# A change to a kernel

A Trainium2 kernel in Tile. Each change is traced through the code before it is run; then its result is given, and at the end why.

## The inputs

From the reference program:

~~~python
D_MODEL = 1024
BATCH = 1
SEQ = 2048
DEPTH = 1
DEC_BATCH = 8
DEC_SEQ = 16
PAST_LEN = 2048
CHUNK = 64
N_META = 16
A_HEADS = 8
A_HEAD_DIM = 64
A_WIDTH = A_HEADS * A_HEAD_DIM
A_DECAY_LORA = 64
A_AAA_LORA = 64
A_GATE_LORA = 128
A_COLS = 3 * A_WIDTH + A_DECAY_LORA + A_AAA_LORA + A_GATE_LORA
B_HEADS = 4
B_HEAD_DIM = 128
B_WIDTH = B_HEADS * B_HEAD_DIM
B_CONV = 4
B_COLS = 4 * B_WIDTH + 2 * B_HEADS
D_MIX = A_WIDTH + B_WIDTH
D_IN = A_COLS + B_COLS
D_FF = 2816
FFN_CONV = 3
RMS_EPS = 1e-6
GN_EPS = 64e-5
kernel_name = "hymba_rwkv7_mlstm_convffn_stream_step"
_first_inputs = setup_inputs
_narrow_inputs = setup_inputs
~~~

The reference program's inputs, by name, type and shape:

~~~text
x_prompt: float32 [1, 2048, 1024]
x_sample: float32 [8, 16, 1024]
state_rwkv_shift: float32 [1, 8, 1792]
state_rwkv_wkv: float32 [1, 8, 8, 64, 64]
state_mlstm_conv: float32 [1, 8, 3, 1024]
state_mlstm_C: float32 [1, 8, 4, 128, 128]
state_mlstm_n: float32 [1, 8, 4, 128]
state_mlstm_m: float32 [1, 8, 4]
state_ffn_conv: float32 [1, 8, 2, 2816]
meta_tokens: float32 [16, 1024]
norm_mix: float32 [1, 1024]
w_in: float32 [1, 1024, 3848]
a_mu: float32 [1, 1792]
a_w0: float32 [1, 512]
a_w2: float32 [1, 64, 512]
a_a0: float32 [1, 512]
a_a2: float32 [1, 64, 512]
a_g2: float32 [1, 128, 512]
a_k_k: float32 [1, 512]
a_k_a: float32 [1, 512]
a_r_k: float32 [1, 512]
a_ln_w: float32 [1, 512]
a_ln_b: float32 [1, 512]
b_conv_w: float32 [1, 4, 1024]
b_conv_b: float32 [1, 1024]
b_i_bias: float32 [1, 4]
b_f_bias: float32 [1, 4]
b_hn_w: float32 [1, 512]
w_out: float32 [1, 1024, 1024]
norm_ffn: float32 [1, 1024]
w_up: float32 [1, 1024, 5632]
ffn_conv_w: float32 [1, 3, 2816]
ffn_conv_b: float32 [1, 2816]
w_down: float32 [1, 2816, 1024]
norm_final: float32 [1024]
~~~

## The kernel

This version passes the check below. Parts that the changes do not touch are left out, as marked.

~~~python
import math
from contextlib import ExitStack
import numpy as np
import concourse.bass as bass
import concourse.tile as tile
from concourse import mybir
from concourse._compat import with_exitstack
F32 = mybir.dt.float32
F32R = mybir.dt.float32r
AF = mybir.ActivationFunctionType
ALU = mybir.AluOpType
PSUM = bass.MemoryType.PSUM
DRAM = bass.MemoryType.DRAM
D = 1024
KD = D // 128
NS, LS = 8, 16
NSAMP = NS * LS
NMETA = 16
SEQ = 2048
NT = NSAMP + NMETA + SEQ
PAD = 48
N0 = 272
NW = 384
SEGS = [(0, N0)] + [(N0 + i * NW, NW) for i in range(5)]
GROUPS = [[0, 1], [2, 3], [4, 5]]
FF = 2816
NFF = FF // 128
CHUNKS = [(0, 5), (5, 10), (10, 14), (14, 18), (18, 22)]
EPS = 1e-6
GN_EPS = 64e-5
NEG = -1.0e30
DK = 128 ** -0.5
CDEC = -0.5 * math.exp(-0.5)
def staggered(segs, lag):
    return [(t - i * lag, g) for t in range(KD + lag * (len(segs) - 1)) for i, g in enumerate(segs) if 0 <= t - i * lag < KD]
PAR = {}
_o = 0
# ... lines 38 to 41 left out
NPAR = _o
CT_R, CT_K, CT_V, CT_WA, CT_G, CT_Q2, CT_K2, CT_V2, CT_O2, CT_GATE = 0, 4, 8, 12, 13, 14, 18, 22, 26, 30
def consts():
    c = {}
    p = np.arange(128)
    s, t = p % 64, np.arange(64)
    c["ident"] = np.eye(128)
    c["id64"] = (s[:, None] == t[None]).astype(float)
    st, inc = (s[:, None] < t[None]), (s[:, None] <= t[None])
    blk = (s[:, None] // 16 == t[None] // 16)
    c["msk"] = np.concatenate([st, inc, st & blk, inc & blk], 1)
    lev = []
    for l in (4, 5):
        m = 1 << l
        lev.append((s[:, None] // (2 * m) == t[None] // (2 * m)) & ((s[:, None] // m) % 2 == 0) & ((t[None] // m) % 2 == 1))
    c["lev"] = np.concatenate(lev, 1)
    j = np.arange(128)
    ok = p[:, None] <= j[None]
    oks = ok & (p[:, None] // 16 == j[None] // 16)
    c["mm"] = np.concatenate([np.where(ok, 0.0, NEG), np.where(oks, 0.0, NEG)], 1)
    c["seq8"] = (p[:, None] // 16 == np.arange(8)[None])
    c["seq4"] = (s[:, None] // 16 == np.arange(4)[None])
    c["blk"] = (p[:, None] // 64 == j[None] // 64)
    c["one"] = np.ones((128, 1))
    c["id16"] = np.broadcast_to(np.eye(16).reshape(1, 256), (128, 256))
    off, o = {}, 0
    arrs = []
    for k, v in c.items():
        v = np.ascontiguousarray(v, dtype=np.float32)
        off[k] = (o, v.shape[1])
        o += v.shape[1]
        arrs.append(v)
    return np.concatenate(arrs, 1), off
CONST, COFF = consts()
@with_exitstack
def trunk_kernel(ctx: ExitStack, tc: tile.TileContext, A):
    nc = tc.nc
    V, S, G, T = nc.vector, nc.scalar, nc.gpsimd, nc.tensor
    cp = ctx.enter_context(tc.tile_pool(name="cp", bufs=1))
    dr = ctx.enter_context(tc.tile_pool(name="dr", bufs=1, space=DRAM))
    wp = ctx.enter_context(tc.tile_pool(name="wp", bufs=1))
    big = ctx.enter_context(tc.tile_pool(name="big", bufs=4))
    cst = cp.tile([128, CONST.shape[1]], F32, name="cst")
    par = cp.tile([128, NPAR], F32, name="par")
    late = []
    def C(n, rows=128):
        o, w = COFF[n]
        return cst[:rows, o:o + w]
    def PR(n, i, w=1):
        o = PAR[n][0]
        return par[:, o + i:o + i + w]
    mhalf = cp.tile([128, 8], F32, name="mhalf")
    V.memset(mhalf, -0.5)
    ident, id64, blk, one = C("ident"), C("id64"), C("blk"), C("one")
    def derived(n, w, op):
        t = cp.tile([128, w], F32, name="d_" + n)
        late.append(lambda: op(t))
        return t
    def half(n):
        w = PAR[n][1]
        return derived(n, w, lambda t: V.tensor_scalar(t, PR(n, 0, w), 0.5, None, op0=ALU.mult))
# ... lines 103 to 106 left out
    yd = [dr.tile([128, KD, n], F32, name=f"yd{s}") for s, (_, n) in enumerate(SEGS)]
    def f32(ap):
        return ap.bitcast(F32)
    def mmd(out, lhsT, rhs, start=True, stop=True):
        for h in (0, 64):
            T.matmul(out[h:h + 64], lhsT[h:h + 64], rhs[h:h + 64], start=start, stop=stop)
    def gemm(ps, pairs):
        n = len(pairs)
        for i, (wh, wl, xh, xl) in enumerate(pairs):
            T.matmul(ps, wh, xh, start=(i == 0), stop=False)
            T.matmul(ps, wh, xl, start=False, stop=False)
            T.matmul(ps, wl, xh, start=False, stop=(i == n - 1))
    def tok_tiles(n):
        return [(o, min(128, n - o)) for o in range(0, n, 128)]
    def rs_bcast(ps, ss, rs, n):
        G.tensor_scalar(rs, ss, 1.0 / D, EPS, op0=ALU.mult, op1=ALU.add)
        G.tensor_tensor(rs, rs, mhalf[:, :3], op=ALU.pow)
        for i, (o, r) in enumerate(tok_tiles(n)):
            T.matmul(ps[:, o:o + r], rs[:r, i:i + 1].to_broadcast([r, 128]), ident[:r, :r], start=True, stop=True)
    def split_acts(name, n, src=None, scale=None, raws=None):
        hi, lo = (big.tile([128, KD, NW], F32R, name=name + x, tag="big") for x in ("hi", "lo"))
        for k0 in range(0, KD, 2):
            raw = raws[k0 // 2] if raws else wp.tile([128, 2, NW], F32, name="xraw", tag="xraw", bufs=2)
            if src is not None:
                nc.sync.dma_start(raw[:, :, :n], src[:, k0:k0 + 2])
            if scale is not None:
                for j in range(2):
                    scale(raw[:, j, :n], k0 + j)
            S.copy(hi[:, k0:k0 + 2, :n], raw[:, :, :n])
            V.tensor_tensor(lo[:, k0:k0 + 2, :n], raw[:, :, :n], f32(hi[:, k0:k0 + 2, :n]), op=ALU.subtract)
        return hi, lo
    def load_w(src, cache=None):
        nk = src.shape[1]
        w = wp.tile([128, 2, KD, 128], F32R, name="w", tag="w", bufs=3)
        hi, lo = w[:, 0], w[:, 1]
        if cache in WC:
            nc.gpsimd.dma_start(w, WC[cache][:])
            return hi, lo
        raw = wp.tile([128, KD, 128], F32, name="wraw", tag="wraw", bufs=2)
        nc.sync.dma_start(raw[:, :nk], src)
        S.copy(hi[:, :nk], raw[:, :nk])
        V.tensor_tensor(lo[:, :nk], raw[:, :nk], f32(hi[:, :nk]), op=ALU.subtract)
        if cache is not None:
            WC[cache] = dr.tile([128, 2, KD, 128], F32R, name=f"wc{cache}")
            nc.scalar.dma_start(f32(WC[cache][:]), f32(w))
        return hi, lo
    WC = {}
    with ExitStack() as p1:
        pool = lambda n, b, **k: p1.enter_context(tc.tile_pool(name=n, bufs=b, **k))
        kp = pool("kp", 1)
        ep = pool("ep", 1)
        sp = pool("sp", 2)
        stp = pool("stp", 2)
        ps = pool("ps", 1, space=PSUM)
        def pt(tag, shape=(128, 512), bufs=None):
            b = {"gm": 2, "a": 1, "m": 2, "iv": 1, "ch": 2}[tag]
            return ps.tile(list(shape), F32, name="ps_" + tag, tag=tag, bufs=b)
        raws = [ep.tile([128, 2, NW], F32, name=t, tag=t, bufs=2) for t in ("kb", "ar", "kb", "ar")]
        for i, raw in enumerate(raws):
            (nc.sync, nc.scalar)[i % 2].dma_start(raw[:, :, :N0], A["xT"][:, 2 * i:2 * i + 2, :N0])
        nc.scalar.dma_start(par, A["par"])
        nc.sync.dma_start(cst, A["cst"])
        for op in late:
            op()
        lw2 = kp.tile([128, 2, 512], F32, name="lw2")
        nc.sync.dma_start(lw2, A["lora"])
        shs = kp.tile([128, 14, 8], F32, name="shs")
        nc.sync.dma_start(shs, A["st_shift"])
        cvs = kp.tile([128, 8, 8, 3], F32, name="cvs")
        nc.sync.dma_start(cvs, A["st_conv"])
        ns0 = kp.tile([128, 4, 8], F32, name="ns0")
        nc.sync.dma_start(ns0, A["st_n"])
        gb = kp.tile([4, 10], F32, name="gb")
        nc.sync.dma_start(gb, A["gb"])
        so_sh = kp.tile([128, 14, 9], F32, name="so_sh")
        so_cv = kp.tile([128, 8, 9, 3], F32, name="so_cv")
        so_m = kp.tile([4, 9], F32, name="so_m")
        h_sh = kp.tile([128, 14], F32, name="h_sh")
        h_cv = kp.tile([128, 8, 3], F32, name="h_cv")
        mp = kp.tile([4, 1], F32, name="mp")
        V.memset(mp, 0.0)
        s0 = [big.tile([128, KD * NW], F32, name=f"s0{i}", tag="big") for i in range(2)]
        cns2 = [t[:, 0:1056].rearrange("p (q e) -> p q e", e=132) for t in s0]
        zs2 = [t[:, 1056:1568].rearrange("p (q d) -> p q d", d=64) for t in s0]
        uv = s0[0][:, 1568:2080].rearrange("p (a q d) -> p a q d", a=2, d=64)
        sz2 = [t[:, 2080:2336].rearrange("p (i t) -> p i t", i=2) for t in s0]
        cq = s0[0][:, 2336:2464]
        qn = s0[0][:, 2464:2592]
        ve = s0[1][:, 2336:2336 + 516].rearrange("p (q e) -> p q e", e=129)
        zrow = kp.tile([4, 1], F32, name="zrow")
        V.memset(zrow, 0.0)
        stk = kp.tile([128, NW], F32, name="stk")
        V.memset(stk, 0.0)
        Z = []
        CN = []
        for u in range(4):
            z = stp.tile([128, 64], F32, name=f"z{u}")
            V.memset(z, 0.0)
            Z.append(z)
            cn = stp.tile([128, 132], F32, name=f"cn{u}")
            V.memset(cn, 0.0)
            CN.append(cn)
        def build_h0():
            n = SEGS[0][1]
            acc = et("gg")
            for k in range(KD):
                q = et(("rm", "km", "vm")[k % 3]) if k else acc
                S.activation(q[:, :n], raws[k // 2][:, k % 2, :n], AF.Square)
                if k:
                    V.tensor_tensor(acc[:, :n], acc[:, :n], q[:, :n], op=ALU.add)
            ss = sp.tile([128, 3], F32, name="ss")
            rs = sp.tile([128, 3], F32, name="rs")
# ... lines 219 to 226 left out
            return split_acts("h", n, None, lambda r, k: V.scalar_tensor_tensor(
                r, r, PR("nm", k), rb[:, :n], op0=ALU.mult, op1=ALU.mult), raws)
        def build_h(s):
            c0, n = SEGS[s]
            tt = tok_tiles(n)
            ss = sp.tile([128, 3], F32, name="ss")
            rs = sp.tile([128, 3], F32, name="rs")
            if n % 128:
                G.memset(ss, 1.0)
            for i, (o, r) in enumerate(tt):
                xt = wp.tile([128, D], F32, name="xt", tag="wraw", bufs=2)
                nc.sync.dma_start(xt[:r], A["x"][c0 + o:c0 + o + r])
                S.activation(xt[:r], xt[:r], AF.Square, accum_out=ss[:r, i:i + 1])
            rb = pt("m")
            rs_bcast(rb, ss, rs, n)
            return split_acts("h", n, A["xT"][:, :, c0:c0 + n], lambda r, k: V.scalar_tensor_tensor(
                r, r, PR("nm", k), rb[:, :n], op0=ALU.mult, op1=ALU.mult))
        def proj(w, h, s):
            n = SEGS[s][1]
            p = pt("gm")
            gemm(p[:, :n], [(w[0][:, k], w[1][:, k], h[0][:, k, :n], h[1][:, k, :n]) for k in range(KD)])
            return p
        def et(tag, w=NW, bufs=2):
            return ep.tile([128, w], F32, name=tag, tag=tag, bufs=bufs)
        def mcols(s):
            return 320 if s == 0 else NW
        def shifted(w, h, s, ct, out):
            n = SEGS[s][1]
            p = proj(w, h, s)
            pb = et("pb", 388, 2)
            last = s == len(SEGS) - 1
            parts = []
# ... lines 259 to 274 left out
            for cur, prev, o in parts:
                S.activation(o, cur, AF.Copy, scale=mu1[:, ct:ct + 1])
                V.scalar_tensor_tensor(o, prev, PR("mu", ct), o, op0=ALU.mult, op1=ALU.add)
        def eparts(s):
            return [(0, 8, 16, 0), (128, 3, 64, 136)] if s == 0 else [(0, 6, 64, 0)]
        def gates(w, h, s):
            n, m = SEGS[s][1], mcols(s)
            p = proj(w, h, s)
            li, lf, b, ga, gB = (et(t, NW, 1)[0:4] for t in ("th", "ta", "cs", "bf", "sq"))
            ng = ep.tile([4, NW], F32, name="g_ng", tag="g_ng", bufs=2)
            blks = [(0, 8, 16), (128, 3, 64)] if s == 0 else [(0, 3, 128)]
            if s == 0:
                cols = [((0, 128), (0, 128)), ((128, N0), (176, 320))]
                V.memset(li[:, 128:176], NEG)
            else:
                cols = [((0, n), (0, n))]
            for (a0, a1), (b0, b1) in cols:
                S.activation(li[:, b0:b1], p[0:4, a0:a1], AF.Identity, bias=gb[:, 0:1])
                S.activation(lf[:, b0:b1], p[32:36, a0:a1], AF.Identity, bias=gb[:, 1:2])
# ... lines 294 to 297 left out
            if s == 0:
                V.memset(lf[:, 128:176], 0.0)
            chunks = [(o + i * bl, bl) for o, nb, bl in blks for i in range(nb)]
            for o, bl in chunks:
                V.tensor_tensor_scan(b[:, o:o + bl], one[0:4].to_broadcast([4, bl]), lf[:, o:o + bl], 0.0, op0=ALU.mult, op1=ALU.add)
            V.tensor_tensor(stk[0:4, :m], li[:, :m], b[:, :m], op=ALU.subtract)
            g = stk[0:4]
            for o, bl in chunks:
                V.tensor_tensor_scan(ga[:, o:o + bl], zrow.to_broadcast([4, bl]), g[:, o:o + bl], NEG, op0=ALU.add, op1=ALU.max)
            decs = sp.tile([4, 11], F32, name="decs")
            m0t = sp.tile([4, 4], F32, name="m0t")
            di = 0
            for o, nb, bl in blks:
                w3 = lambda t: t[:, o:o + nb * bl].rearrange("p (b t) -> p b t", t=bl)
                end = lambda t: w3(t)[:, :, bl - 1]
                if nb == 8:
                    m0 = gb[:, 2:10]
                    V.tensor_tensor(so_m[:, 0:8], m0, end(ga), op=ALU.max)
                    V.tensor_tensor(so_m[:, 0:8], so_m[:, 0:8], end(b), op=ALU.add)
                else:
# ... lines 318 to 321 left out
                    if s == len(SEGS) - 1:
                        V.tensor_copy(so_m[:, 8:9], m0t[:, 3:4])
                m0b = m0.unsqueeze(2).to_broadcast([4, nb, bl])
                V.tensor_tensor(w3(ga), w3(ga), m0b, op=ALU.max)
                gl = end(ga)
                V.tensor_tensor(decs[:, di:di + nb], m0, gl, op=ALU.subtract)
                V.tensor_tensor(w3(gB), w3(g), gl.unsqueeze(2).to_broadcast([4, nb, bl]), op=ALU.subtract)
                S.activation(w3(stk[32:36]), w3(gB), AF.Exp)
                V.tensor_tensor(w3(gB), m0b, w3(ga), op=ALU.subtract)
# ... lines 331 to 336 left out
            tm = ep.tile([128, 4, 4, 4], F32, name="g_tm", tag="g_tm", bufs=2)
            for i, (o, L, _) in enumerate(mchunks(s)):
# ... lines 339 to 341 left out
                else:
                    T.matmul(q[:L, :128], stk[:, o:o + L], ident, start=True, stop=True)
                q4 = q[:L, :128].rearrange("p (k e) -> p k e", e=32)[:, :, 0:4]
                S.copy(tm[:L, i], q4)
                V.tensor_scalar(tm[:L, i, 1], tm[:L, i, 1], DK, None, op0=ALU.mult)
            q = pt("m")
            dec = ep.tile([128, 4, 11], F32, name="g_dec", tag="g_dec", bufs=2)
            for hh in range(4):
                T.matmul(q[:, hh * 16:hh * 16 + di], ident[0:4, hh:hh + 1].to_broadcast([4, 128]), decs[:, :di], start=True, stop=True)
            S.copy(dec[:, :, :di], q[:, :64].rearrange("p (h e) -> p h e", e=16)[:, :, :di])
            return ng, tm, dec
        def mchunks(s):
            return [(0, 128, 1), (128, 64, 0), (192, 64, 0), (256, 64, 0)] if s == 0 else [(i * 128, 128, 0) for i in range(3)]
        def store_y(u, s, y):
            n = SEGS[s][1]
            if s == 0:
                nc.sync.dma_start(yd[s][:, u, 0:128], y[:, 0:128])
                nc.sync.dma_start(yd[s][:, u, 128:N0], y[:, 176:320])
            else:
                nc.sync.dma_start(yd[s][:, u], y[:, :n])
        def rwkv(u, s, ws, h, lo1, lo2):
            m = mcols(s)
            rm, km, vm = et("rm"), et("km"), et("vm")
            for w, ct, o in ((ws[1], CT_K + u, km), (ws[0], CT_R + u, rm), (ws[2], CT_V + u, vm)):
                shifted(w, h, s, ct, o)
            us = slice(u * 128, (u + 1) * 128)
            pw = pt("gm")
            T.matmul(pw[:, :m], lw2[0:64, 0, us], lo1[0:64, :m], start=True, stop=True)
            th = et("th", NW, 1)
            S.activation(th[:, :m], pw[:, :m], AF.Tanh, bias=w0h[:, u:u + 1], scale=0.5)
            pa = pt("gm")
            T.matmul(pa[:, :m], lw2[64:128, 0, us], lo1[64:128, :m], start=True, stop=True)
            ta = et("ta", NW, 1)
            S.activation(ta[:, :m], pa[:, :m], AF.Tanh, bias=a0h[:, u:u + 1], scale=0.5)
            pg = pt("gm")
            T.matmul(pg[:, :m], lw2[:, 1, us], lo2[:, :m], start=True, stop=True)
            gg = et("gg")
            S.copy(gg[:, :m], pg[:, :m])
            parts = eparts(s)
            def ev(t, p, a):
                o, nb, bl, eo = p
                return t[:, eo:eo + nb * (bl + 1)].rearrange("p (b t) -> p b t", t=bl + 1)[:, :, a:a + bl]
            def cv(t, p):
                o, nb, bl, eo = p
                return t[:, o:o + nb * bl].rearrange("p (b t) -> p b t", t=bl)
            V.tensor_scalar(th[:, :m], th[:, :m], CDEC, CDEC, op0=ALU.mult, op1=ALU.add)
            cs = et("cs", NW, 1)
            e1 = et("e1", 392, 2)
            for p in parts:
                o, nb, bl, eo = p
                G.memset(e1[:, eo:eo + nb * (bl + 1)].rearrange("p (b t) -> p b t", t=bl + 1)[:, :, 0:1], 1.0)
                for i in range(nb):
                    w = slice(o + i * bl, o + (i + 1) * bl)
                    V.tensor_tensor_scan(cs[:, w], one.to_broadcast([128, bl]), th[:, w], 0.0, op0=ALU.mult, op1=ALU.add)
                S.activation(ev(e1, p, 1), cv(cs, p), AF.Exp)
            S.activation(cs[:, :m], cs[:, :m], AF.Exp, scale=-1.0)
            pls = sp.tile([128, 11], F32, name="pls", tag="pls", bufs=3)
            if s == 0:
                G.tensor_copy(pls[:, 0:8].unsqueeze(2), e1[:, :136].rearrange("p (b t) -> p b t", t=17)[:, :, 16:17])
            pn, eo = (3, 136) if s == 0 else (6, 0)
            G.tensor_copy(pls[:, 11 - pn:].unsqueeze(2), e1[:, eo:eo + pn * 65].rearrange("p (b t) -> p b t", t=65)[:, :, 64:65])
            kf, bf = ta, et("bf", NW, 1)
            V.tensor_scalar(bf[:, :m], ta[:, :m], kk2[:, u:u + 1], kk2[:, u:u + 1], op0=ALU.mult, op1=ALU.add)
            V.tensor_scalar(kf[:, :m], ta[:, :m], ka2[:, u:u + 1], ka1[:, u:u + 1], op0=ALU.mult, op1=ALU.add)
            sq = et("sq", NW, 1)
            S.activation(sq[:, :m], km[:, :m], AF.Square, scale=PR("k_k", u))
            kb = ep.tile([128, 2, NW], F32, name="kb", tag="kb", bufs=2)
            ar = ep.tile([128, 2, NW], F32, name="ar", tag="ar", bufs=2)
            kE = cs
            G.tensor_tensor(kE[:, :m], km[:, :m], cs[:, :m], op=ALU.mult)
            for p in parts:
                V.scalar_tensor_tensor(cv(ar[:, 0], p), cv(km, p), PR("k_k", u), ev(e1, p, 0), op0=ALU.mult, op1=ALU.mult)
                G.tensor_tensor(cv(ar[:, 1], p), cv(rm, p), ev(e1, p, 1), op=ALU.mult)
            V.tensor_tensor(kb[:, 0, :m], kE[:, :m], bf[:, :m], op=ALU.mult)
            V.tensor_tensor(kb[:, 1, :m], kE[:, :m], kf[:, :m], op=ALU.mult)
            G.tensor_tensor(kf[:, :m], km[:, :m], kf[:, :m], op=ALU.mult)
            V.scalar_tensor_tensor(rm[:, :m], rm[:, :m], PR("r_k", u), kf[:, :m], op0=ALU.mult, op1=ALU.mult)
# ... lines 419 to 423 left out
            r2 = sp.tile([128, 6], F32, name="r2")
            V.tensor_scalar(r2[:, :nch], pq[:, :nch], 1e-12, None, op0=ALU.add)
            V.reciprocal(r2[:, :nch], r2[:, :nch])
            if s == 0:
# ... lines 428 to 430 left out
                for q in range(8):
                    mmd(psz[:, :, q * 16:(q + 1) * 16], zs[:, q], ar[:, :, q * 16:(q + 1) * 16])
                S.copy(sz, psz)
            cgroups = [[0, 1], [2, 3], [4]] if s == 0 else [[0, 1], [2, 3], [4, 5]]
            ad = dr.tile([6, 128, 16], F32, name=f"ad{u}_{s}")
            cm = sp.tile([128, 6, 16], F32, name="cm", tag="cm", bufs=1)
            SC, SG = {}, {}
            for cg in cgroups:
                smp = s == 0 and cg[0] == 0
                k = len(cg)
                psS = pt("a", (128, 2, 2, 128))
                for i, c in enumerate(cg):
                    for X in range(2):
                        mmd(psS[:, i, X], kb[:, X, cl(c)], ar[:, :, cl(c)])
                mk = C("msk")[:, 128:256] if smp else C("msk")[:, 0:128]
                sc = sp.tile([128, 2, 448], F32, name="scs", tag="scs", bufs=6)
                for i, c in enumerate(cg):
                    V.scalar_tensor_tensor(sc[:, i, 0:128], psS[:, i, 0], r2[:, c:c + 1], mk, op0=ALU.mult, op1=ALU.mult)
                dg = sp.tile([128, 2, 4, 16], F32, name="dg", tag="dg", bufs=1)
                V.tensor_tensor(dg[:, :k], sc[:, :k, 0:64].rearrange("p c (b j) -> p c b j", j=16),
                                C("seq4").unsqueeze(1).unsqueeze(3).to_broadcast([128, k, 4, 16]), op=ALU.mult)
                V.tensor_reduce(cm[:, cg[0]:cg[0] + k], dg[:, :k].rearrange("p c b j -> p c j b"), axis=mybir.AxisListType.X, op=ALU.add)
                V.tensor_tensor(sc[:, :k, 320:448], psS[:, :k, 1], mk.unsqueeze(1).to_broadcast([128, k, 128]), op=ALU.mult)
                psT = pt("a", (128, 3, 128))
                gc = slice(cg[0] * 64, (cg[-1] + 1) * 64)
                for j, src in enumerate((kb[:, 0, gc], kb[:, 1, gc], vm[:, gc])):
                    if k == 2:
                        T.transpose(psT[:, j], src, ident)
                    else:
                        T.matmul(psT[:64, j], src, ident, start=True, stop=True)
                for i, c in enumerate(cg):
                    for q in range(2):
                        S.copy(sc[q * 64:q * 64 + 64, i, 128:320].rearrange("p (j d) -> p j d", d=64), psT[i * 64:i * 64 + 64, :, q * 64:q * 64 + 64])
                V.tensor_tensor(sc[:, :k, 128:192], sc[:, :k, 128:192], r2[:, cg[0]:cg[0] + k].unsqueeze(2).to_broadcast([128, k, 64]), op=ALU.mult)
                SG[cg[0]] = sc
                for i, c in enumerate(cg):
                    SC[c] = sc[:, i]
            pb = pt("a")
            T.matmul(pb[:, :m], blk, rm[:, :m], start=True, stop=True)
            bo = et("bo")
            V.tensor_tensor(bo[:, :m], pb[:, :m], vm[:, :m], op=ALU.mult)
            nb = 8 * nch
            bt = sp.tile([48, 16, 16], F32, name="bt", tag="bt", bufs=1)
            nc.sync.dma_start(ad[:nch].rearrange("c p j -> p c j"), cm[:, :nch])
            nc.sync.dma_start(bt[:nb].rearrange("q i j -> q (i j)"), ad[:nch].rearrange("c (g i) j -> (c g) (i j)", i=16))
            tb = sp.tile([48, 2, 16, 16], F32, name="tb", tag="tb", bufs=1)
            tmp = sp.tile([48, 64], F32, name="ttmp", tag="ttmp", bufs=1)
            G.tensor_copy(tb[:nb, 0], C("id16")[:nb].rearrange("p (i j) -> p i j", j=16))
            for j in range(15):
                x, y = 15 - j, j + 1
                tv = tmp[:nb, :x * y].rearrange("p (x y) -> p x y", y=y)
                G.tensor_tensor(tv, bt[:nb, j, j + 1:].unsqueeze(2).to_broadcast([nb, x, y]),
                                tb[:nb, 0, j, :y].unsqueeze(1).to_broadcast([nb, x, y]), op=ALU.mult)
                G.tensor_tensor(tb[:nb, 0, j + 1:, :y], tb[:nb, 0, j + 1:, :y], tv, op=ALU.subtract)
            G.tensor_copy(tb[:nb, 1], tb[:nb, 0].rearrange("p i j -> p j i"))
            td = dr.tile([2, nb, 256], F32, name=f"td{u}_{s}")
            nc.sync.dma_start(td[:].rearrange("a q e -> q a e"), tb[:nb].rearrange("p a i j -> p a (i j)"))
            ct = sp.tile([128, 2 * nch, 16], F32, name="ct", tag="ct", bufs=1)
            nc.sync.dma_start(ct, td[:].rearrange("a (c g) (i j) -> (g i) (a c) j", g=8, j=16))
            TAg = []
            for cg in cgroups:
                TA = sp.tile([128, 2, 2, 64], F32, name="TA", tag="TA", bufs=6)
                TAg.append(TA)
                k, c0 = len(cg), cg[0]
                for a in range(2):
                    G.tensor_tensor(TA[:, a, :k].rearrange("p c (b j) -> p c b j", j=16),
                                    ct[:, a * nch + c0:a * nch + c0 + k].unsqueeze(2).to_broadcast([128, k, 4, 16]),
                                    C("seq4").unsqueeze(1).unsqueeze(3).to_broadcast([128, k, 4, 16]), op=ALU.mult)
            def chain():
                st = sp.tile([128, 6, 6], F32, name="bst")
                mv = sp.tile([128, 6, 2], F32, name="bmv")
                yn = et("yn", NW, 2)
                def levels(cg, TA):
                    k, c0 = len(cg), cg[0]
                    if s > 0 or c0 > 0:
                        cL = sp.tile([128, 2, 2, 64], F32, name="cL", tag="cL", bufs=2)
                        lev = C("lev").rearrange("p (l t) -> p l t", t=64)
                        for i, c in enumerate(cg):
                            V.tensor_tensor(cL[:, :, i], SC[c][:, 0:64].unsqueeze(1).to_broadcast([128, 2, 64]), lev, op=ALU.mult)
                        for l in range(2):
                            pi = pt("iv", (128, 2, 2, 64))
                            for i, c in enumerate(cg):
                                mmd(pi[:, 0, i], cL[:, l, i], TA[:, 0, i])
                            wv = sp.tile([128, 2, 64], F32, name="wv", tag="wv")
                            S.copy(wv[:, :k], pi[:, 0, :k])
                            pj = pt("iv", (128, 2, 2, 64))
                            for i, c in enumerate(cg):
                                mmd(pj[:, 0, i], TA[:, 1, i], wv[:, i])
                                if l == 0:
                                    mmd(pj[:, 1, i], wv[:, i], TA[:, 1, i])
                            V.tensor_tensor(TA[:, :2 - l, :k], TA[:, :2 - l, :k], pj[:, :2 - l, :k], op=ALU.subtract)
                    pp = pt("iv", (128, 2, 128))
                    for i, c in enumerate(cg):
                        mmd(pp[:, i], TA[:, 0, i], SC[c][:, 64:192])
                    S.activation(SG[c0][:, :k, 64:192], pp[:, :k], AF.Copy, scale=-1.0)
                for gi, cg in enumerate(cgroups):
                    levels(cg, TAg[gi])
                    smp = s == 0 and cg[0] == 0
                    for i, c in enumerate(cg):
# ... lines 530 to 534 left out
                        else:
                            mmd(pw[:, :64], ar[:, 0, cl(c)], Z[u], start=False, stop=True)
                        wt = sp.tile([128, 64], F32, name="wt", tag="wt")
                        S.copy(wt, pw[:, :64])
# ... lines 539 to 545 left out
                        else:
# ... lines 547 to 550 left out
                            zf = sp.tile([128, 64], F32, name="zf", tag="zf")
                            S.activation(zf, Z[u], AF.Copy, scale=pl)
                            zn = stp.tile([128, 64], F32, name=f"z{u}")
# ... lines 554 to 573 left out
            def post(st, mv, yn):
                rs = sp.tile([128, 6], F32, name="brs")
# ... lines 576 to 595 left out
        def conv4(w, h, s, j, out):
# ... lines 597 to 615 left out
            m = mcols(s)
            ac = et("th", NW, 1)
            for view, o in parts:
                av = ac[:, :128].rearrange("p (s t) -> p s t", t=16) if (s == 0 and len(view(0).shape) == 3) else (ac[:, 128:320] if s == 0 else ac[:, :n])
                V.tensor_scalar(av, view(3), cwh[:, 24 + j:25 + j], cbh[:, j:j + 1], op0=ALU.mult, op1=ALU.add)
                for i in (2, 1, 0):
                    V.scalar_tensor_tensor(av, view(i), cwh[:, i * 8 + j:i * 8 + j + 1], av, op0=ALU.mult, op1=ALU.add)
            t = et("ta", NW, 1)
            S.activation(t[:, :m], ac[:, :m], AF.Tanh)
            V.scalar_tensor_tensor(out[:, :m], t[:, :m], 1.0, ac[:, :m], op0=ALU.add, op1=ALU.mult)
        def mlstm(hd, s, ws, h, gt):
            ng, tm, dec = gt
            n, m = SEGS[s][1], mcols(s)
            qs, ks, vs = et("rm"), et("km"), et("vm")
            conv4(ws[0], h, s, hd, qs)
            conv4(ws[1], h, s, 4 + hd, ks)
            cols = [((0, 128), (0, 128)), ((128, N0), (176, 320))] if s == 0 else [((0, n), (0, n))]
            p = proj(ws[2], h, s)
            og = et("og", NW, 1)
            if s == 0:
                G.memset(vs[:, 128:176], 0.0)
# ... lines 637 to 640 left out
            for (a0, a1), (b0, b1) in cols:
                S.activation(og[:, b0:b1], p[:, a0:a1], AF.Tanh, scale=0.5)
            V.tensor_scalar(og[:, :m], og[:, :m], hnh[:, hd:hd + 1], hnh[:, hd:hd + 1], op0=ALU.mult, op1=ALU.add)
            chs = mchunks(s)
            nd = ep.tile([128, 4, 132], F32, name="nd", tag="nd", bufs=1)
            ss = sp.tile([128, 4], F32, name="mss")
            for i, (o, L, smp) in enumerate(chs):
                cc = slice(o, o + L)
                psT = pt("m", (128, 2, 128))
                for j, src in enumerate((vs, ks)):
                    if L == 128:
                        T.transpose(psT[:, j], src[:, cc], ident)
                    else:
                        T.matmul(psT[:L, j], src[:, cc], ident, start=True, stop=True)
                vt = sp.tile([128, 132], F32, name="vt", tag="vt")
                G.memset(vt[:, 128:129], 1.0)
                S.copy(vt[:L, :128], psT[:L, 0])
                kw = sp.tile([128, 128], F32, name="kw", tag="kw")
                S.activation(kw[:L], psT[:L, 1], AF.Copy, scale=tm[:L, i, 1, hd:hd + 1])
                psS = pt("m", (128, 2, 128))
                T.matmul(psS[:L, 0, :L], ks[:, cc], qs[:, cc], start=True, stop=True)
                T.matmul(psS[:L, 1, :L], ident[0:4, hd:hd + 1].to_broadcast([4, L]), ng[:, cc], start=True, stop=True)
                wv = sp.tile([128, 128], F32, name="mw", tag="mw")
                mk = C("mm")[:L, 128:128 + L] if smp else C("mm")[:L, 0:L]
                V.scalar_tensor_tensor(wv[:L, :L], psS[:L, 1, :L], tm[:L, i, 0, hd:hd + 1], mk, op0=ALU.add, op1=ALU.min)
                S.activation(wv[:L, :L], wv[:L, :L], AF.Exp)
                V.scalar_tensor_tensor(wv[:L, :L], psS[:L, 0, :L], DK, wv[:L, :L], op0=ALU.mult, op1=ALU.mult)
                if smp:
                    cns = cns2[hd % 2]
                    nc.sync.dma_start(cns[:, :, :128], A["st_C"][hd])
                    G.tensor_copy(cns[:, :, 128:129], ns0[:, hd].unsqueeze(2))
                    V.tensor_tensor(qn.rearrange("p (q t) -> p q t", t=16), qs[:, cc].rearrange("p (q t) -> p q t", t=16),
                                    ns0[:, hd].unsqueeze(2).to_broadcast([128, 8, 16]), op=ALU.mult)
                    psq = pt("m")
                    for q in range(8):
# ... lines 676 to 679 left out
                if smp:
                    T.transpose(pn[:, 1, :128], cq, ident)
                    T.matmul(pn[:, 1, 128:129], qn, one, start=True, stop=True)
                else:
                    T.matmul(pn[:L, 1, :129], qs[:, cc], CN[hd][:, :129], start=True, stop=True)
                ti = sp.tile([128, 132], F32, name="ti", tag="ti")
                S.activation(ti[:L, :129], pn[:L, 1, :129], AF.Copy, scale=tm[:L, i, 2, hd:hd + 1])
                V.tensor_tensor(nd[:L, i, :129], pn[:L, 0, :129], ti[:L, :129], op=ALU.add)
                S.activation(ti[:L, :128], nd[:L, i, :128], AF.Square, accum_out=ss[:L, i:i + 1])
                if smp:
                    for q0, q1 in ((0, 3), (3, 6), (6, 8)):
                        k, w = q1 - q0, (q1 - q0) * 129
                        V.tensor_tensor(ve[:, :k], vt[:, :129].unsqueeze(1).to_broadcast([128, k, 129]),
                                        C("seq8")[:, q0:q1].unsqueeze(2).to_broadcast([128, k, 129]), op=ALU.mult)
                        pc = pt("m")
                        T.matmul(pc[:, :w], kw, ve[:, :k].rearrange("p q d -> p (q d)"), start=True, stop=True)
                        for q in range(q0, q1):
                            V.scalar_tensor_tensor(cns[:, q, :129], cns[:, q, :129], dec[:, hd, q:q + 1],
                                                   pc[:, (q - q0) * 129:(q - q0 + 1) * 129], op0=ALU.mult, op1=ALU.add)
                    nc.scalar.dma_start(A["o_sC"][hd], cns[:, :, :129])
                else:
                    di = i + 7 if s == 0 else i
                    pc = pt("m")
                    T.matmul(pc[:, :129], kw[:L], vt[:L, :129], start=True, stop=True)
                    cn = stp.tile([128, 132], F32, name=f"cn{hd}")
                    V.scalar_tensor_tensor(cn[:, :129], CN[hd][:, :129], dec[:, hd, di:di + 1], pc[:, :129], op0=ALU.mult, op1=ALU.add)
                    CN[hd] = cn
            fb = sp.tile([128, 4, 3], F32, name="mfb")
            batches = [(0, 1, 128), (1, 4, 64)] if s == 0 else [(0, 3, 128)]
# ... lines 709 to 719 left out
            for i, (o, L, smp) in enumerate(chs):
                V.tensor_scalar(nd[:L, i, :128], nd[:L, i, :128], fb[:L, i, 2:3], None, op0=ALU.mult)
                if L == 128:
                    T.transpose(pyt[:, o:o + L], nd[:, i, :128], ident)
                else:
                    T.matmul(pyt[:, o:o + L], nd[:L, i, :128], ident[:L, :L], start=True, stop=True)
            y = et("yo", NW, 2)
            V.tensor_tensor(y[:, :m], pyt[:, :m], og[:, :m], op=ALU.mult)
            store_y(4 + hd, s, y)
        slots = [(s, u, u) for s in range(len(SEGS)) for u in range(4)]
        slots = slots[:-2] + [(5, 2, None), (5, 3, 2), (5, None, 3)]
        pend = None
        h = build_h0()
        for s, u, hd in slots:
            post = pend() if pend else None
            pend = None
            if u == 0:
                m = mcols(s)
                lo1 = et("lo1", NW, 1)
                shifted(load_w(A["w_in"][CT_WA], CT_WA), h, s, CT_WA, lo1)
                S.activation(lo1[0:64, :m], lo1[0:64, :m], AF.Tanh)
                lo2 = et("lo2", NW, 1)
                shifted(load_w(A["w_in"][CT_G], CT_G), h, s, CT_G, lo2)
                S.activation(lo2[:, :m], lo2[:, :m], AF.Tanh, scale=0.5)
# ... lines 744 to 746 left out
            if u == 0:
                gt = gates(load_w(A["w_in"][CT_GATE], CT_GATE), h, s)
            if hd is not None:
                mlstm(hd, s, [load_w(A["w_in"][c + hd], c + hd) for c in (CT_Q2, CT_K2, CT_V2, CT_O2)], h, gt)
            if post:
                post()
# ... lines 753 to 755 left out
                h = hn_
        for u in range(4):
            nc.scalar.dma_start(A["o_pwkv"][u], Z[u])
            nc.scalar.dma_start(A["o_pC"][u], CN[u][:, :129])
        nc.scalar.dma_start(A["o_shift"], so_sh)
        nc.scalar.dma_start(A["o_conv"], so_cv)
        nc.scalar.dma_start(A["o_m"], so_m)
    with ExitStack() as p2:
        pool = lambda n, b, **k: p2.enter_context(tc.tile_pool(name=n, bufs=b, **k))
        kp = pool("kp2", 1)
        accp = pool("acc", 4)
        gp = pool("gp", 1)
        ep = pool("ep2", 2)
        sp = pool("sp2", 2)
        ps = pool("ps2", 1, space=PSUM)
        def pt(tag, shape=(128, 512)):
            b = {"up": 4, "dn": 3, "rb": 1}[tag]
            return ps.tile(list(shape), F32, name="pf_" + tag, tag=tag, bufs=b)
        fst = kp.tile([128, NFF, 8, 2], F32, name="fst")
        nc.scalar.dma_start(fst, A["st_ffn"])
        h_f = kp.tile([128, NFF, 2], F32, name="h_f")
        so_ffn = kp.tile([128, NFF, 9, 2], F32, name="so_ffn")
        def square_sum(acc, src, k, n):
            if k == 0:
                S.activation(acc[:, :n], src, AF.Square)
                return
            q = ep.tile([128, NW], F32, name="nsq", tag="nsq")
            S.activation(q[:, :n], src, AF.Square)
            (V if k == KD - 1 else G).tensor_tensor(acc[:, :n], acc[:, :n], q[:, :n], op=ALU.add)
        def rstd(acc, n):
            pr = pt("rb")
            tt = tok_tiles(n)
            ss = sp.tile([128, 3], F32, name="ss")
            rs = sp.tile([128, 3], F32, name="rs")
# ... lines 790 to 798 left out
        def mm(tag, w, x, n):
            p = pt(tag)
            gemm(p[:, :n], [(w[0][:, i], w[1][:, i], xh, xl) for i, (xh, xl) in enumerate(x)])
            return p[:, :n]
        def kparts(h, n):
            return [(h[0][:, k, :n], h[1][:, k, :n]) for k in range(KD)]
        CM = max(b - a for a, b in CHUNKS)
        for segs in GROUPS:
            X, H, Q = {}, {}, {}
            for s in segs:
                c0, n = SEGS[s]
                X[s] = accp.tile([128, KD, NW], F32, name="x2", tag="x2")
                nc.scalar.dma_start(X[s][:, :, :n], A["xT"][:, :, c0:c0 + n])
                H[s] = split_acts("y", n, yd[s])
                Q[s] = ep.tile([128, NW], F32, name="nacc", tag="nacc")
            W = {}
# ... lines 815 to 821 left out
            for s in segs:
# ... lines 823 to 826 left out
                Q[s] = ep.tile([128, NW], F32, name="nacc", tag="nacc")
            for f0, f1 in CHUNKS:
                gl = {}
                for f in range(f0, f1):
                    wu, wg = load_w(A["w_up"][f]), load_w(A["w_up"][NFF + f])
                    for s in segs:
# ... lines 833 to 835 left out
                        ub = ep.tile([128, 388], F32, name="ub", tag="ub")
                        ac = ep.tile([128, NW], F32, name="ac", tag="ac")
# ... lines 838 to 857 left out
                        th = ep.tile([128, NW], F32, name="fth", tag="fth")
# ... lines 859 to 861 left out
                        gh = gp.tile([128, NW], F32R, name="gh", tag="g", bufs=4 * CM + 6)
                        gw = gp.tile([128, NW], F32R, name="gw", tag="g", bufs=4 * CM + 6)
# ... lines 864 to 866 left out
                W = {}
# ... lines 868 to 883 left out
_OUTS = {"o_y": (128, KD, NT), "o_shift": (128, 14, 9), "o_conv": (128, 8, 9, 3), "o_m": (4, 9),
# ... lines 885 to 892 left out
    def vec(v):
        return v.reshape(-1, 128).T
# ... lines 895 to 903 left out
    def tiles(w):
        return w.reshape(w.shape[0] // 128, 128, w.shape[1] // 128, 128).transpose(2, 1, 0, 3)
# ... lines 906 to 938 left out
    return tuple(np.ascontiguousarray(v) for v in r)
def kernel(**inputs):
# ... lines 941 to 945 left out
    for name, a in layout(inputs).items():
        arrays[f"in_{name}_dram"] = a
        aps[name] = nc.dram_tensor(f"in_{name}_dram", a.shape, F32, kind="ExternalInput").ap()
    for name, shape in _OUTS.items():
        aps[name] = nc.dram_tensor(f"out_{name}_dram", shape, F32, kind="ExternalOutput").ap()
# ... lines 951 to 955 left out
~~~

## The check

Each version is built for the chip and then run in the instruction-level simulator with its race detector on. The run must end, and the outputs must be finite and agree with the reference within bounds. A version can fail by a data race, a semaphore race, a deadlock, NaN or inf, wrong values, a read of memory that it has not written, or a refusal by the build. The simulator fills memory that was never written with NaN and refuses most reads of bytes that still belong to an earlier tile. Tile gives a tile its slot at its first write; tiles of one tag take their slots in the order in which the code first writes them, while other ready work may be reordered; a deadlock over slots is found when the kernel is built.

## Change 1, to the kernel above

~~~diff
--- before.py
+++ after.py
@@ -63,7 +63,6 @@
     c["seq4"] = (s[:, None] // 16 == np.arange(4)[None])
     c["blk"] = (p[:, None] // 64 == j[None] // 64)
     c["one"] = np.ones((128, 1))
-    c["id16"] = np.broadcast_to(np.eye(16).reshape(1, 256), (128, 256))
     off, o = {}, 0
     arrs = []
     for k, v in c.items():
@@ -137,12 +136,12 @@
         return hi, lo
     def load_w(src, cache=None):
         nk = src.shape[1]
-        w = wp.tile([128, 2, KD, 128], F32R, name="w", tag="w", bufs=3)
+        w = wp.tile([128, 2, KD, 128], F32R, name="w", tag="w", bufs=4)
         hi, lo = w[:, 0], w[:, 1]
         if cache in WC:
             nc.gpsimd.dma_start(w, WC[cache][:])
             return hi, lo
-        raw = wp.tile([128, KD, 128], F32, name="wraw", tag="wraw", bufs=2)
+        raw = raws_of[-1].tile([128, KD, 128], F32, name="wraw", tag="wraw")
         nc.sync.dma_start(raw[:, :nk], src)
         S.copy(hi[:, :nk], raw[:, :nk])
         V.tensor_tensor(lo[:, :nk], raw[:, :nk], f32(hi[:, :nk]), op=ALU.subtract)
@@ -150,9 +149,10 @@
             WC[cache] = dr.tile([128, 2, KD, 128], F32R, name=f"wc{cache}")
             nc.scalar.dma_start(f32(WC[cache][:]), f32(w))
         return hi, lo
-    WC = {}
+    WC, raws_of = {}, []
     with ExitStack() as p1:
         pool = lambda n, b, **k: p1.enter_context(tc.tile_pool(name=n, bufs=b, **k))
+        raws_of.append(pool("wr", 2))
         kp = pool("kp", 1)
         ep = pool("ep", 1)
         sp = pool("sp", 2)
@@ -161,7 +161,8 @@
         def pt(tag, shape=(128, 512), bufs=None):
             b = {"gm": 2, "a": 1, "m": 2, "iv": 1, "ch": 2}[tag]
             return ps.tile(list(shape), F32, name="ps_" + tag, tag=tag, bufs=b)
-        raws = [ep.tile([128, 2, NW], F32, name=t, tag=t, bufs=2) for t in ("kb", "ar", "kb", "ar")]
+        raws = [ep.tile([128, 2, NW], F32, name=t, tag=t, bufs=b) for t, b in (("kb", 1), ("ar", 2), ("ar", 2))]
+        raws.append(wp.tile([128, 2, NW], F32, name="xraw", tag="xraw", bufs=2))
         for i, raw in enumerate(raws):
             (nc.sync, nc.scalar)[i % 2].dma_start(raw[:, :, :N0], A["xT"][:, 2 * i:2 * i + 2, :N0])
         nc.scalar.dma_start(par, A["par"])
@@ -197,6 +198,7 @@
         V.memset(zrow, 0.0)
         stk = kp.tile([128, NW], F32, name="stk")
         V.memset(stk, 0.0)
+        ngs = kp.tile([128, NW], F32, name="ngs")
         Z = []
         CN = []
         for u in range(4):
@@ -234,7 +236,7 @@
             if n % 128:
                 G.memset(ss, 1.0)
             for i, (o, r) in enumerate(tt):
-                xt = wp.tile([128, D], F32, name="xt", tag="wraw", bufs=2)
+                xt = raws_of[-1].tile([128, D], F32, name="xt", tag="wraw")
                 nc.sync.dma_start(xt[:r], A["x"][c0 + o:c0 + o + r])
                 S.activation(xt[:r], xt[:r], AF.Square, accum_out=ss[:r, i:i + 1])
             rb = pt("m")
@@ -281,7 +283,7 @@
             n, m = SEGS[s][1], mcols(s)
             p = proj(w, h, s)
             li, lf, b, ga, gB = (et(t, NW, 1)[0:4] for t in ("th", "ta", "cs", "bf", "sq"))
-            ng = ep.tile([4, NW], F32, name="g_ng", tag="g_ng", bufs=2)
+            ng = ngs[32 * (s % 2):32 * (s % 2) + 4]
             blks = [(0, 8, 16), (128, 3, 64)] if s == 0 else [(0, 3, 128)]
             if s == 0:
                 cols = [((0, 128), (0, 128)), ((128, N0), (176, 320))]
@@ -386,7 +388,7 @@
                 return t[:, o:o + nb * bl].rearrange("p (b t) -> p b t", t=bl)
             V.tensor_scalar(th[:, :m], th[:, :m], CDEC, CDEC, op0=ALU.mult, op1=ALU.add)
             cs = et("cs", NW, 1)
-            e1 = et("e1", 392, 2)
+            e1 = et("e1", 392, 1)
             for p in parts:
                 o, nb, bl, eo = p
                 G.memset(e1[:, eo:eo + nb * (bl + 1)].rearrange("p (b t) -> p b t", t=bl + 1)[:, :, 0:1], 1.0)
@@ -405,7 +407,7 @@
             V.tensor_scalar(kf[:, :m], ta[:, :m], ka2[:, u:u + 1], ka1[:, u:u + 1], op0=ALU.mult, op1=ALU.add)
             sq = et("sq", NW, 1)
             S.activation(sq[:, :m], km[:, :m], AF.Square, scale=PR("k_k", u))
-            kb = ep.tile([128, 2, NW], F32, name="kb", tag="kb", bufs=2)
+            kb = ep.tile([128, 2, NW], F32, name="kb", tag="kb", bufs=1)
             ar = ep.tile([128, 2, NW], F32, name="ar", tag="ar", bufs=2)
             kE = cs
             G.tensor_tensor(kE[:, :m], km[:, :m], cs[:, :m], op=ALU.mult)
@@ -475,7 +477,8 @@
             nc.sync.dma_start(bt[:nb].rearrange("q i j -> q (i j)"), ad[:nch].rearrange("c (g i) j -> (c g) (i j)", i=16))
             tb = sp.tile([48, 2, 16, 16], F32, name="tb", tag="tb", bufs=1)
             tmp = sp.tile([48, 64], F32, name="ttmp", tag="ttmp", bufs=1)
-            G.tensor_copy(tb[:nb, 0], C("id16")[:nb].rearrange("p (i j) -> p i j", j=16))
+            G.memset(tb[:nb, 0], 0.0)
+            G.memset(tb[:nb, 0].rearrange("p i j -> p (i j)")[:, 0:256:17], 1.0)
             for j in range(15):
                 x, y = 15 - j, j + 1
                 tv = tmp[:nb, :x * y].rearrange("p (x y) -> p x y", y=y)
@@ -489,7 +492,7 @@
             nc.sync.dma_start(ct, td[:].rearrange("a (c g) (i j) -> (g i) (a c) j", g=8, j=16))
             TAg = []
             for cg in cgroups:
-                TA = sp.tile([128, 2, 2, 64], F32, name="TA", tag="TA", bufs=6)
+                TA = sp.tile([128, 2, 2, 64], F32, name="TA", tag="TA", bufs=4)
                 TAg.append(TA)
                 k, c0 = len(cg), cg[0]
                 for a in range(2):
@@ -659,7 +662,7 @@
                 S.activation(kw[:L], psT[:L, 1], AF.Copy, scale=tm[:L, i, 1, hd:hd + 1])
                 psS = pt("m", (128, 2, 128))
                 T.matmul(psS[:L, 0, :L], ks[:, cc], qs[:, cc], start=True, stop=True)
-                T.matmul(psS[:L, 1, :L], ident[0:4, hd:hd + 1].to_broadcast([4, L]), ng[:, cc], start=True, stop=True)
+                T.matmul(psS[:L, 1, :L], ident[32 * (s % 2):32 * (s % 2) + 4, 32 * (s % 2) + hd:32 * (s % 2) + hd + 1].to_broadcast([4, L]), ng[:, cc], start=True, stop=True)
                 wv = sp.tile([128, 128], F32, name="mw", tag="mw")
                 mk = C("mm")[:L, 128:128 + L] if smp else C("mm")[:L, 0:L]
                 V.scalar_tensor_tensor(wv[:L, :L], psS[:L, 1, :L], tm[:L, i, 0, hd:hd + 1], mk, op0=ALU.add, op1=ALU.min)
@@ -762,6 +765,7 @@
         nc.scalar.dma_start(A["o_m"], so_m)
     with ExitStack() as p2:
         pool = lambda n, b, **k: p2.enter_context(tc.tile_pool(name=n, bufs=b, **k))
+        raws_of.append(pool("wr2", 2))
         kp = pool("kp2", 1)
         accp = pool("acc", 4)
         gp = pool("gp", 1)
~~~

### Trace

1. Hunks in order.
 - `id16` leaves the constants (`cst` shrinks by 256 columns).
 - Tag `w` goes from 3 to 4 slots. `wraw` moves from `wp` to `raws_of[-1]`, a two-slot pool.
 - `raws_of` is created, and pool `wr` opens in p1.
 - The start `raws` become kb(1), ar(2), ar(2), plus one `xraw` from `wp`.
 - `ngs` [128, 384] is added to `kp`; `xt` follows `wraw`.
 - `ng` becomes partitions 0:4 or 32:36 of `ngs`.
 - `e1` goes 2→1, `kb` 2→1, `TA` 6→4.
 - Two memsets build the identity in `tb`.
 - The `ng` matmul takes its selector from `ident` at the same quadrant.
 - Pool `wr2` opens in p2.

2. `id16`: its printed reader `C("id16")` is replaced in the same diff. `COFF` is computed from the dict, so later offsets would follow, and `cst` takes `CONST.shape[1]`. The lines of `layout` that supply `A["cst"]` are left out. The printed width is derived, not fixed.

3. Identity: `tb[:nb, 0]` is [nb,16,16], contiguous in each partition. Flattened to 256, `0:256:17` gives 0, 17, ..., 255: 16 elements, element 17i being row i, column i. That equals the old `np.eye(16)` row. The zero memset covers all 256 first. Both are GpSimd writes in SBUF, each core on its own partitions, and Tile orders the overlapping writes and the later `tensor_tensor`. At j=0, `tb[:nb, 0, 0, :1]` reads 1.0; at j=14, y=15 reads row 14, columns 0..14, all written.

4. `w` with four slots: `mlstm` builds a list of four `load_w` results. With three slots the fourth first write had to wait for the release of an older tile; with four it waits only on tiles loaded before this list. All of those readers stand earlier in the code, so no cycle is added. The cached path writes all of `w` by `nc.gpsimd.dma_start(w, WC[cache][:])`, as before.

5. `wraw`: is `raws_of[-1]` valid at each call? `wr` is appended before the first p1 load, `wr2` before the first p2 load, and no printed load stands between the blocks. Both tile shapes take 4096 bytes per partition, and the pool supplies bufs=2. `WC` and `raws_of` are both bound before p1 runs. When p1 closes, `wr` ends with it, and p2's `[-1]` names the new pool, not the closed one.

6. Start `raws`: four tiles hold k-pairs 0..3. Slots: kb has one slot and one tile; ar has two slots and two tiles; xraw has two slots and one tile. All four can be resident together, so `build_h0` can read them all. `split_acts` uses `raws[k0 // 2]` and takes no fresh xraw there. The first rwkv `kb` write comes after `build_h0` in the code, so the slot comes free. Every tag keeps one bufs value at its two printed sites (`xraw` is 2 in both).

7. `kb` and `e1` with one slot. Does anything read the old tile after the next unit first writes it? Slot order is `post = pend()`, then rwkv of the next unit, then `post()`. The chain of unit u is therefore traced before unit u+1 writes `kb` or `e1`. Only `post` comes after. Printed readers of `kb` are the psS matmuls and the psT transposes, and `e1` is read for `ar` and `pls`, all inside rwkv's own body. Parts of `chain` and nearly all of `post` are left out; a `kb` reader there cannot be seen. On the printed lines the tile is released in time.

8. `TA` with four slots. One unit makes three tiles (three cgroups) before its chain runs: 3 ≤ 4. First unit: slots 0, 1, 2. Next unit: slot 3, then slots 0 and 1, whose readers are `levels` calls in the chain already traced. A middle or last segment also has three groups. `levels` rewrites TA in place before that release. No cycle arises. `scs` keeps its 6.

9. `ng` at partitions 32:36 when s is odd. The lhsT is `ident[32:36, 32+hd:33+hd]` broadcast to [4, L]: row 32+k equals 1 only for k=hd. The rhs is `ngs[32:36, cc]`. Both start at 32, a legal row position, so out[i,j] = ng[hd, j] as before. For even s the indices reduce to the old ones.

10. PSUM for that product: `psS[:L, 0]` is written by a matmul over all 128 rows, `psS[:L, 1]` by one at row group 1, both in one bank. The Trainium skill's PSUM page warns of different row tiles writing a bank at once. The full-array matmul occupies row group 1 too, so these are not two disjoint row tiles. The columns are disjoint, and the second `start` clears bits only after the first single-shot product is complete, with no later accumulation. The old row-group-0 form had the same overlap with the full array.

11. Reuse of `ngs`: s=0 and s=2 share 0:4, s=1 and s=3 share 32:36. Unit `gates(s+2)` follows all `mlstm` calls of s in the code, and Tile orders write after read by range. The rotation is the one two buffers gave.

12. Who writes `ng`? Those lines in `gates` are left out. A single-source write from quadrant 0 into quadrant 1 would be like `S.activation(w3(stk[32:36]), w3(gB), ...)`. Whether a two-input instruction mixes `ng` with a quadrant-0 tile cannot be seen, and such mixing is what the Trainium skill's VectorE page says the back end refuses. This remains open.

13. Space in p1: +8192 (w), −1024 (id16), +1536 (`ngs`), −3072 (`g_ng`), −1568 (e1), −3072 (kb), −2048 (TA) = −1056 bytes per partition. It shrinks.

14. Space in p2: +8192 − 1024 = +7168. Printed sum: cst 973·4 = 3892; w 32768; xraw 6144; wraw 8192; big 49152; acc 49152; g 26·1536 = 39936; ep2 (nsq, nacc, ac, fth 12288, ub 3136) 15424; kp2 about 3168. That makes about 207828 against about 212,800, leaving about 5 KB for `par`, derived vectors, small statistics and unseen tags. `NPAR` and hidden ep2 tags are not printed, so the total cannot be closed, but nothing printed exceeds the limit.

15. Weighing: no printed line yields a fault. The riskiest new access is the quadrant-1 `ng` product, closed by the paired `ident[32 * (s % 2)...]` slice. Among the residual doubts are the unseen writers of `ng` and p2 space, both of which would be build refusals. The forecast is a pass.

Verdict before the run: it passes the check (chance of passing: 75 in 100).

### Result

The version passed the check.

## Why change 1 passed

A near version was refused by the build:

~~~text
ValueError: Not enough space for pool "stp" with 6.25 kb per partition, max_allocated=0 in MemoryType.SB. There was 0.625 kb per partition left
  Pool allocated at kernel.py:155
  line 952, in kernel: trunk_kernel(tc, aps)
~~~

From that version to this one (the hunks that bear on the fault; 4 others are left out):

~~~diff
--- before.py
+++ after.py
@@ -64,5 +64,4 @@
     c["blk"] = (p[:, None] // 64 == j[None] // 64)
     c["one"] = np.ones((128, 1))
-    c["id16"] = np.broadcast_to(np.eye(16).reshape(1, 256), (128, 256))
     off, o = {}, 0
     arrs = []
@@ -162,5 +162,6 @@
             b = {"gm": 2, "a": 1, "m": 2, "iv": 1, "ch": 2}[tag]
             return ps.tile(list(shape), F32, name="ps_" + tag, tag=tag, bufs=b)
-        raws = [ep.tile([128, 2, NW], F32, name=t, tag=t, bufs=2) for t in ("kb", "ar", "kb", "ar")]
+        raws = [ep.tile([128, 2, NW], F32, name=t, tag=t, bufs=b) for t, b in (("kb", 1), ("ar", 2), ("ar", 2))]
+        raws.append(wp.tile([128, 2, NW], F32, name="xraw", tag="xraw", bufs=2))
         for i, raw in enumerate(raws):
             (nc.sync, nc.scalar)[i % 2].dma_start(raw[:, :, :N0], A["xT"][:, 2 * i:2 * i + 2, :N0])
@@ -198,4 +199,5 @@
         stk = kp.tile([128, NW], F32, name="stk")
         V.memset(stk, 0.0)
+        ngs = kp.tile([128, NW], F32, name="ngs")
         Z = []
         CN = []
@@ -282,5 +284,5 @@
             p = proj(w, h, s)
             li, lf, b, ga, gB = (et(t, NW, 1)[0:4] for t in ("th", "ta", "cs", "bf", "sq"))
-            ng = ep.tile([4, NW], F32, name="g_ng", tag="g_ng", bufs=2)
+            ng = ngs[32 * (s % 2):32 * (s % 2) + 4]
             blks = [(0, 8, 16), (128, 3, 64)] if s == 0 else [(0, 3, 128)]
             if s == 0:
@@ -387,5 +389,5 @@
             V.tensor_scalar(th[:, :m], th[:, :m], CDEC, CDEC, op0=ALU.mult, op1=ALU.add)
             cs = et("cs", NW, 1)
-            e1 = et("e1", 392, 2)
+            e1 = et("e1", 392, 1)
             for p in parts:
                 o, nb, bl, eo = p
@@ -406,5 +408,5 @@
             sq = et("sq", NW, 1)
             S.activation(sq[:, :m], km[:, :m], AF.Square, scale=PR("k_k", u))
-            kb = ep.tile([128, 2, NW], F32, name="kb", tag="kb", bufs=2)
+            kb = ep.tile([128, 2, NW], F32, name="kb", tag="kb", bufs=1)
             ar = ep.tile([128, 2, NW], F32, name="ar", tag="ar", bufs=2)
             kE = cs
@@ -476,5 +478,6 @@
             tb = sp.tile([48, 2, 16, 16], F32, name="tb", tag="tb", bufs=1)
             tmp = sp.tile([48, 64], F32, name="ttmp", tag="ttmp", bufs=1)
-            G.tensor_copy(tb[:nb, 0], C("id16")[:nb].rearrange("p (i j) -> p i j", j=16))
+            G.memset(tb[:nb, 0], 0.0)
+            G.memset(tb[:nb, 0].rearrange("p i j -> p (i j)")[:, 0:256:17], 1.0)
             for j in range(15):
                 x, y = 15 - j, j + 1
@@ -490,5 +493,5 @@
             TAg = []
             for cg in cgroups:
-                TA = sp.tile([128, 2, 2, 64], F32, name="TA", tag="TA", bufs=6)
+                TA = sp.tile([128, 2, 2, 64], F32, name="TA", tag="TA", bufs=4)
                 TAg.append(TA)
                 k, c0 = len(cg), cg[0]
@@ -660,5 +663,5 @@
                 psS = pt("m", (128, 2, 128))
                 T.matmul(psS[:L, 0, :L], ks[:, cc], qs[:, cc], start=True, stop=True)
-                T.matmul(psS[:L, 1, :L], ident[0:4, hd:hd + 1].to_broadcast([4, L]), ng[:, cc], start=True, stop=True)
+                T.matmul(psS[:L, 1, :L], ident[32 * (s % 2):32 * (s % 2) + 4, 32 * (s % 2) + hd:32 * (s % 2) + hd + 1].to_broadcast([4, L]), ng[:, cc], start=True, stop=True)
                 wv = sp.tile([128, 128], F32, name="mw", tag="mw")
                 mk = C("mm")[:L, 128:128 + L] if smp else C("mm")[:L, 0:L]
~~~

The risk is SBUF space in the first block. Both versions have `bufs=4` on `w`; the near one lacked the cuts that pay for the fourth slot of 8192 bytes. The message says pool "stp" needs 6.25 kb (6400 bytes: two slots of four `z` at 256 and four `cn` at 528 padded to 544) and 0.625 kb (640 bytes) is left. It is 5760 bytes short.

The differing lines free, per partition: `id16` 1024, two `g_ng` slots 3072, one `e1` slot 1568, one `kb` slot 3072, two `TA` slots 2048, together 10784. `ngs` costs 1536, so the net is 9248, leaving 3488 after `stp`. Moving `wraw` to pool `wr` changes no bytes there: 8192 either way.

The deciding rule, from the message, is that a pool must fit in what is left.

The cuts stay correct on the printed lines. `post = pend() if pend else None` traces the earlier chain, which reads `TA`, before new tiles are made. Three `TA` tiles per unit fit four slots. The start `raws` take one `kb`, two `ar` and one `xraw`, so all four are resident. The two memsets write the identity that `id16` held, and `ident[32 * (s % 2):...]` starts on the same partition as `ng`.

On a chip. No chip run of this version is shown, and a pass in the simulator leaves that open.

The trace in hindsight. The forecast was right. Step 13 decided it: its −1056 is 8192 − 9248, and the near version's message confirms the space was needed. Step 7 rested on left-out lines of `chain` and `post` for any late reader of `kb`, step 12 on the unseen writers of `ng`, and step 14 on `NPAR` and unseen tags, with about 5,000 bytes left over its printed 207828. The result settles these three for build and simulator: no slot deadlock, no refused operand, and enough room in the second block.

To carry over. When a change adds a slot to a large tag in a nearly full SBUF, add up the bytes that its other lines free, with tiles padded to 32 bytes, and check that in each tag cut to fewer slots a tile's printed readers are traced before the first write that needs its slot again.
